# Transformer layer: gated convolutions, neighbourhood attention, cross attention and an MLP

A Trainium2 kernel in Tile, and a series of changes to it. Each change is traced through the code, then its result is given.

The kernel normalises a 512 by 1024 input and passes it through long and short gated convolutions and windowed attention, then through cross attention and an MLP. Most large matrix products run as three matmuls in `mm3`, on operands that ScalarE rounds to a high part and VectorE or GpSimd reduces to a low remainder. TensorE accumulates in two groups of four PSUM banks, tagged `mm` and `aux`; ScalarE and VectorE move the results to SBUF, and SyncE loads weights and stages spectra and values through DRAM. Waits between engines follow from which instruction reads or writes which tile, and a slot passes to the next tile of its tag only when every access of the earlier tile is done.

## The inputs

The reference program's inputs, by name, type and shape:

~~~text
x: float32 [1, 512, 1024]
mem: float32 [1, 256, 1024]
norm_gains: float32 [1, 6, 1024]
mem_norm: float32 [1, 1024]
w_in: float32 [1, 1024, 7680]
gate_bias: float32 [1, 3, 1024]
hy_short_w: float32 [1, 3, 1536]
hy_w1: float32 [1, 33, 64]
hy_b1: float32 [1, 64]
hy_w2: float32 [1, 64, 64]
hy_b2: float32 [1, 64]
hy_w3: float32 [1, 64, 2048]
hy_freq: float32 [1, 2, 64]
hy_bias: float32 [1, 2, 512]
na_rpb: float32 [1, 8, 15, 31]
sc_conv_w: float32 [1, 3, 512]
w_branch: float32 [1, 3, 512, 1024]
w_out: float32 [1, 1024, 1024]
xa_wq: float32 [1, 1024, 1024]
xa_wkv: float32 [1, 1024, 2048]
xa_wo: float32 [1, 1024, 1024]
ffn_up: float32 [1, 1024, 5632]
ffn_conv: float32 [1, 3, 5632]
ffn_down: float32 [1, 2816, 1024]
~~~

## The kernel

This version passes the check below. Parts that the changes do not touch are left out, as marked.

~~~python
from contextlib import ExitStack
from itertools import islice
import concourse.bass as bass
from concourse import mybir
F32 = mybir.dt.float32
F32R = mybir.dt.float32r
ACT = mybir.ActivationFunctionType
ALU = mybir.AluOpType
AX = mybir.AxisListType
PSUM = bass.MemoryType.PSUM
P = 128
L = 512
D = 1024
M = 256
KD = D // P
CH = 512
FF = 2816
KF = FF // P
EPS = 1e-6
PI = 3.1415925
GM = 0
GB = GM + 8
HYW = GB + 24
SCW = HYW + 36
FFW = SCW + 12
NCOL = FFW + 132
def f(ap):
    return ap.bitcast(F32)
def rev(ap):
    pat = [list(q) for q in ap.ap]
    step, n = pat[-1]
    pat[-1] = [-step, n]
    return bass.AP(ap.tensor, ap.offset + (n - 1) * step, pat)
def shaped(ap, offset, *dims):
    return bass.AP(ap.tensor, ap.offset + offset, [list(ap.ap[0])] + [list(q) for q in dims])
class Trunk:
    def __init__(self, ctx, tc, d, dump=None):
        self.ctx, self.tc, self.nc, self.d = ctx, tc, tc.nc, d
        self.dump = dump or (lambda *a: None)
        self.little = ctx.enter_context(tc.tile_pool(name="little", bufs=1))
        self.base = ctx.enter_context(tc.tile_pool(name="base", bufs=1))
        self.dram = ctx.enter_context(tc.tile_pool(name="scratch", bufs=1, space=bass.MemoryType.DRAM))
        self.psum = ctx.enter_context(tc.tile_pool(name="psum", bufs=1, space=PSUM))
    def pool(self, name, **kw):
        return self.tc.tile_pool(name=name, bufs=1, reuse_waits="tile", **kw)
    def mm_bank(self):
        return self.psum.tile([P, 512], F32, tag="mm", bufs=4, name="mm")
    def aux_bank(self):
        return self.psum.tile([P, 512], F32, tag="aux", bufs=4, name="aux")
    def tmp(self, tag, shape=(P, 512), bufs=2, dtype=F32):
        return self.little.tile(list(shape), dtype, tag=tag, bufs=bufs, name=tag)
    def high(self, out, in_, scale=1.0):
        self.nc.scalar.activation(out=out, in_=in_, func=ACT.Copy, bias=0.0, scale=scale)
    def low(self, out, in_, high, eng=None):
        (eng or self.nc.vector).tensor_tensor(out=out, in0=in_, in1=f(high), op=ALU.subtract)
    def split(self, out_h, out_l, in_, eng=None):
        self.high(out_h, in_)
        self.low(out_l, in_, out_h, eng)
    def mm3(self, out, a, b, first, last):
        (ah, al), (bh, bl) = a, b
        mm = self.nc.tensor.matmul
        mm(out, ah, bh, start=first, stop=False)
        mm(out, ah, bl, start=False, stop=False)
        mm(out, al, bh, start=False, stop=last)
    def block(self, src):
        h = self.base.tile([P, 1024], F32R, tag="wh", bufs=4, name="wh")
        lo = self.base.tile([P, 1024], F32R, tag="wl", bufs=4, name="wl")
        self.load_split(h[:], lo[:], src)
        return h, lo
    def block_parts(self, src):
        raw, h, lo = (self.base.tile([P, 1024], t, tag=tag, bufs=n, name=tag) for tag, t, n in
                      (("wr", F32, 3), ("wh", F32R, 4), ("wl", F32R, 4)))
        for c in self.HALVES:
            self.nc.sync.dma_start(out=raw[:, c], in_=src[:, c])
            self.split(h[:, c], lo[:, c], raw[:, c])
            yield h, lo
    def load_raw(self, src):
        raw = self.base.tile([P, 1024], F32, tag="wr", bufs=3, name="wr")
        self.nc.sync.dma_start(out=raw[:], in_=src)
        return raw
    def load_split(self, h, lo, src, eng=None):
        self.split(h, lo, self.load_raw(src)[:], eng)
    def colvec(self, c):
        return self.cols[:, c : c + 1]
    WARM = 10
    def first_constants(self):
        nc, b = self.nc, self.little
        self.ones = b.tile([P, P], F32, name="ones")
        nc.vector.memset(self.ones[:], 1.0)
        ps = self.aux_bank()
        for i in range(self.WARM):
            nc.tensor.matmul(ps[:, :P], self.ones[:], self.ones[:], start=i == 0, stop=i == self.WARM - 1)
        self.gain0 = b.tile([P, KD], F32, name="gain0")
        nc.sync.dma_start(out=self.gain0[:], in_=self.d["gain0"])
    def constants(self):
        nc, b, d = self.nc, self.little, self.d
        self.cols = b.tile([P, NCOL], F32, name="cols")
        nc.sync.dma_start(out=self.cols[:], in_=d["cols"])
        self.ident = b.tile([P, P], F32, name="ident")
        nc.sync.dma_start(out=self.ident[:], in_=d["ident"])
        self.eps = b.tile([P, 33], F32, name="eps")
        nc.vector.memset(self.eps[:, 0:1], EPS)
    def rstd(self, ssq, n):
        nc, v = self.nc, self.nc.vector
        m, q, r = (self.tmp("rstd" + s, (P, 4), bufs=2)[:, :n] for s in "mqr")
        v.tensor_scalar(out=m, in0=ssq, scalar1=1.0 / D, scalar2=EPS, op0=ALU.mult, op1=ALU.add)
        nc.scalar.activation(out=q, in_=m, func=ACT.Sqrt)
        v.reciprocal(out=r, in_=q)
        v.tensor_tensor(out=q, in0=r, in1=r, op=ALU.mult)
        v.tensor_tensor(out=q, in0=q, in1=m, op=ALU.mult)
        v.tensor_scalar(out=q, in0=q, scalar1=-0.5, scalar2=1.5, op0=ALU.mult, op1=ALU.add)
        v.tensor_tensor(out=r, in0=r, in1=q, op=ALU.mult)
        return r
    def token_squares(self, tot, n):
        ps = self.aux_bank()
        nt, last = n // P, len(tot) - 1
        for j in range(nt):
            for i, t in enumerate(tot):
                self.nc.tensor.matmul(ps[:, j : j + 1], t[:, j * P : (j + 1) * P], self.ones[:, 0:1],
                                      start=j == i == 0, stop=j == nt - 1 and i == last)
        return ps
    def token_rstd(self, pool, ssq, n):
        nc = self.nc
        nt = n // P
        r = self.rstd(ssq[:, :nt], nt)
        bc = self.aux_bank()
        dg = pool.tile([P, nt, P], F32, name="diag")
        nc.vector.tensor_tensor(out=dg[:], in0=shaped(self.ident[:], 0, [0, nt], [1, P]), in1=shaped(r, 0, [1, nt], [0, P]),
                                op=ALU.mult)
        nc.tensor.matmul(bc[:, :n], self.ones[:], dg[:].rearrange("p a b -> p (a b)"), start=True, stop=True)
        return bc, r
    def load_feature(self, pool, src, n, k):
        raw = pool.tile([P, n], F32, tag="nc_raw", bufs=KD, name="nc_raw")
        self.nc.sync.dma_start(out=raw[:], in_=src[:, k, :])
        return raw
    def squares(self, pool, raw, n, tot, square, add):
        sq = pool.tile([P, n], F32, tag="nc_sq", bufs=4, name="nc_sq")
        if square is self.nc.scalar:
            square.activation(out=sq[:], in_=raw[:], func=ACT.Square)
        else:
            square.tensor_tensor(out=sq[:], in0=raw[:], in1=raw[:], op=ALU.mult)
        if tot is not None:
            add.tensor_tensor(out=sq[:], in0=sq[:], in1=tot[:], op=ALU.add)
        return sq
    def normed(self, pool, keep, raw, bc, n, gcol, name):
        t = pool.tile([P, n], F32, tag="nc_sq", bufs=4, name="nc_t")
        self.nc.vector.scalar_tensor_tensor(out=t[:], in0=raw[:], scalar=self.colvec(gcol), in1=bc, op0=ALU.mult, op1=ALU.mult)
        h = keep.tile([P, n], F32R, tag=name + "h", bufs=KD, name=name + "h")
        lo = keep.tile([P, n], F32R, tag=name + "l", bufs=KD, name=name + "l")
        self.split(h[:], lo[:], t[:])
        return h, lo
    def norm_columns(self, pool, src, n, gcol, name, keep, out):
        raws, tot = [], None
        for k in range(KD):
            raws.append(self.load_feature(pool, src, n, k))
            tot = self.squares(pool, raws[k], n, tot, self.nc.scalar, self.nc.vector)
        yield
        bc, _ = self.token_rstd(pool, self.token_squares([tot[:]], n), n)
        out += zip(*[self.normed(pool, keep, raws[k], bc[:, :n], n, gcol + k, name) for k in range(KD)])
        yield
    def open_input(self, pn, pf, keep, ahead, small):
        nc = self.nc
        eh, el, raws = [], [], []
        def feature():
            k = len(raws)
            raws.append(self.load_feature(pn, self.d["xt"], L, k))
            g = self.gain0[:, k : k + 1]
            h = pf.tile([P, L], F32R, tag="h" + "ab"[k // 4], bufs=4, name="eh")
            lo = pf.tile([P, L], F32R, tag="l" + "ab"[k // 4], bufs=4, name="el")
            self.high(h[:], raws[k][:], g)
            nc.vector.scalar_tensor_tensor(out=lo[:], in0=raws[k][:], scalar=g, in1=f(h[:]), op0=ALU.mult, op1=ALU.subtract)
            eh.append(h)
            el.append(lo)
        banks = [self.mm_bank() for _ in range(4)]
        ws = []
        def part(b, ks):
            h, lo = ws[b]
            for k in ks:
                c = slice(k * P, (k + 1) * P)
                self.mm3(banks[b][:], (h[:, c], lo[:, c]), (eh[k][:], el[k][:]), k == 0, k == KD - 1)
        first = self.block_parts(ahead[0])
        feature()
        ws.append(next(first))
        feature()
        next(first)
        feature()
        ws.append(self.block(ahead[1]))
        feature()
        ws.append(self.block(ahead[2]))
        for k in range(4, KD):
            feature()
        small()
        self.constants()
        ws.append(self.block(ahead[3]))
        part(0, range(4))
        part(1, range(4))
        part(2, range(4))
        sine = self.filter_net(pf, self.hy)
        next(sine)
        for k in range(4, KD):
            for b in range(3):
                part(b, (k,))
        wide = [pf.tile([P, 1024], F32, tag="w3" + n, bufs=1, name="sq") for n in "ab"]
        sq = [pn.tile([P, L], F32, tag="nc_sq", bufs=4, name="nc_sq")[:] for _ in range(4)] + [t[:, c] for t in wide for c in self.HALVES]
        for k in range(KD):
            nc.scalar.activation(out=sq[k], in_=raws[k][:], func=ACT.Square)
        next(sine)
        ssq = self.token_squares(sq, L)
        part(3, range(4))
        bc, r = self.token_rstd(pn, ssq, L)
        part(3, range(4, KD))
        self.token_scale = pf.tile([P, P], F32, name="token_scale")
        nc.vector.tensor_copy(out=self.token_scale[:, 0:4], in_=r)
        scale = pf.tile([P, L], F32, name="scale")
        self.high(scale[:], bc[:])
        def scaled(b):
            t = self.tap() if b == 3 else pf.tile([P, L], F32, tag="scaled", bufs=3, name="scaled")
            nc.vector.tensor_tensor(out=t[:], in0=banks[b][:], in1=scale[:], op=ALU.mult)
            return t
        def norm(k):
            t = pn.tile([P, L], F32, tag="nc_sq", bufs=4, name="nc_t")
            nc.vector.scalar_tensor_tensor(out=t[:], in0=raws[k][:], scalar=self.gain0[:, k : k + 1], in1=scale[:],
                                           op0=ALU.mult, op1=ALU.mult)
            h = keep.tile([P, L], F32R, tag="xh", bufs=KD, name="xh")
            lo = keep.tile([P, L], F32R, tag="xl", bufs=KD, name="xl")
            self.split(h[:], lo[:], t[:])
            return h, lo
        return (eh, el), scaled, norm, sine
    def tap(self):
        return self.ht.tile([P, L], F32, tag="tap", bufs=1, name="tap")
    def project(self, src, x, n=L):
        h, lo = self.block(src) if isinstance(src, bass.AP) else src
        ps = self.mm_bank()
        for k in range(KD):
            c = slice(k * P, (k + 1) * P)
            self.mm3(ps[:, :n], (h[:, c], lo[:, c]), (x[0][k][:], x[1][k][:]), k == 0, k == KD - 1)
        return ps
    def projections(self, srcs, x):
        srcs = iter(srcs)
        ws = [self.block(src) for src in islice(srcs, 2)]
        yield
        while ws:
            ws += [self.block(src) for src in islice(srcs, 1)]
            yield self.project(ws.pop(0), x)
    def conv3(self, out, ps, col, spare=False):
        nc = self.nc
        w0, w1, w2 = col
        nc.scalar.activation(out=out, in_=ps, func=ACT.Copy, bias=0.0, scale=self.colvec(w1))
        nc.vector.scalar_tensor_tensor(
            out=out[:, 1:L], in0=ps[:, 0 : L - 1], scalar=self.colvec(w0), in1=out[:, 1:L], op0=ALU.mult, op1=ALU.add
        )
        if spare:
            t = self.tap()
            self.high(t[:, 1:L], ps[:, 1:L], self.colvec(w2))
            nc.gpsimd.tensor_tensor(out=out[:, 0 : L - 1], in0=out[:, 0 : L - 1], in1=t[:, 1:L], op=ALU.add)
        else:
            nc.vector.scalar_tensor_tensor(
                out=out[:, 0 : L - 1], in0=ps[:, 1:L], scalar=self.colvec(w2), in1=out[:, 0 : L - 1], op0=ALU.mult, op1=ALU.add
            )
    def sine(self, pool, ps, rows, bcol, fcol):
        nc, v = self.nc, self.nc.vector
        a, t, n = (pool.tile([P, CH], F32, tag=tag, bufs=b, name=tag)[:rows, :] for tag, b in (("hfa", 2), ("hfb", 2), ("dec", 2)))
# ... lines 263 to 273 left out
    def filter_small(self, pool):
        d = self.d
        self.small = pool.tile([P, 64], F32, name="hysmall")
        self.z = pool.tile([P, CH], F32, tag="dec", bufs=2, name="z")
        self.w12 = pool.tile([33, 64], F32, name="w1"), pool.tile([64, P], F32, name="w2")
        for out, n in ((self.small[:, 0:4], "small"), (self.w12[0][:], "w1"), (self.w12[1][:], "w2")):
            self.nc.sync.dma_start(out=out, in_=d["hy_" + n])
        self.nc.sync.dma_start(out=self.z[:33, :], in_=d["z"])
    def filter_net(self, pool, keep):
# ... lines 283 to 292 left out
        hs = keep.tile([P, L], F32, tag="vx2", bufs=4, name="h2s")[:].bitcast(F32R)
# ... lines 294 to 296 left out
    def filter_mats(self, pool):
        nc, d = self.nc, self.d
        mats = {}
        for n in ("cos", "sin"):
            h, lo = (pool.tile([P, 1024], F32R, name=n + s) for s in "hl")
            for c in self.HALVES:
                raw = pool.tile([P, CH], F32, tag="kt", bufs=4, name="raw")
                nc.sync.dma_start(out=raw[:], in_=d["hy_" + n][:, c])
                self.split(h[:, c], lo[:, c], raw[:], nc.gpsimd)
            mats[n] = tuple(q[:].rearrange("p (a b) -> p a b", a=4) for q in (h, lo))
        self.kd = self.dram.tile([2, 2, P, 8, 256], F32, name="kd")
        return mats
    def filter_taps(self, pool, hs, o):
        nc, d = self.nc, self.d
        w3a, w3b = (pool.tile([P, 1024], F32R, tag="w3" + n, bufs=1, name="w3" + n) for n in "ab")
        raw = self.load_raw(d["hy_w3"][o])
        w3 = pool.tile([P, 1024], F32, tag="w3", bufs=1, name="w3")
# ... lines 314 to 317 left out
        bias = self.mats.tile([1, CH], F32, tag="od", bufs=2, name="hybias")
        nc.sync.dma_start(out=bias[:], in_=d["hy_bias"][:, o, :])
        ab = {}
        for t in range(4):
            dec = pool.tile([P, CH], F32, tag="dec", bufs=2, name="dec")
            nc.sync.dma_start(out=dec[:], in_=d["decay"][:, t, :])
            part = []
            for i, n in enumerate("ab"):
# ... lines 326 to 330 left out
                e = pool.tile([P, CH], F32, tag="hf" + n, bufs=2, name="hf")
# ... lines 332 to 337 left out
            for n, s in zip("ab", part):
                h = pool.tile([P, CH], F32R, tag="h" + n, bufs=4, name="h" + n)
                lo = pool.tile([P, CH], F32R, tag="l" + n, bufs=4, name="l" + n)
# ... lines 341 to 343 left out
    PLACES = ((0, 1), (6, 3), (4, 5), (2, 7))
    def spectra(self, pool, mats, ab, o):
        nc = self.nc
        half = slice(0, P), slice(P, 2 * P)
        for ri, (n, m) in enumerate((("a", "cos"), ("b", "sin"))):
            def product(tiles, fs):
                ps = self.aux_bank()
                for t in tiles:
                    self.mm3(ps[:], tuple(q[:, t, fs] for q in mats[m]), ab[n, t], t == tiles[0], t == tiles[-1])
                return ps
            four, two = product((0,), half[0]), product((1,), half[0])
            odd = [product((2, 3), half[ft]) for ft in range(2)]
            plus, minus = (pool.tile([P, CH], F32, tag="od", bufs=2, name="od") for _ in range(2))
            self.high(minus[:], two[:])
            nc.vector.tensor_tensor(out=plus[:], in0=four[:], in1=minus[:], op=ALU.add)
            nc.vector.tensor_tensor(out=minus[:], in0=four[:], in1=minus[:], op=ALU.subtract)
            for ft, ev in enumerate((plus, minus)):
                for side in range(2):
                    k = pool.tile([P, CH], F32, tag="kt", bufs=4, name="kt")
                    if not ri:
                        nc.vector.tensor_tensor(out=k[:], in0=ev[:], in1=odd[ft][:], op=ALU.subtract if side else ALU.add)
                    elif not side:
                        nc.vector.scalar_tensor_tensor(out=k[:], in0=odd[ft][:], scalar=-1.0, in1=ev[:], op0=ALU.mult, op1=ALU.subtract)
                    else:
                        nc.vector.tensor_tensor(out=k[:], in0=odd[ft][:], in1=ev[:], op=ALU.subtract)
                    nc.sync.dma_start(out=self.kd[o, :, :, self.PLACES[2 * side + ft][ri], :].rearrange("c p x -> p c x"),
                                      in_=k[:].rearrange("p (a b) -> p a b", a=2))
            yield
    def hyena_consts(self, pool):
        nc, d = self.nc, self.d
        self.waves = {}
        raws = [pool.tile([P, 2048], F32, tag="ab", bufs=2, name="raw") for _ in range(2)]
        for i, n in enumerate(("f", "e", "o")):
            raw = raws[i % 2][:, i // 2 * 1024 : (i // 2 + 1) * 1024]
            nc.sync.dma_start(out=raw, in_=d["hy_" + n])
            h, lo = (pool.tile([P, 1024], F32R, name="wave" + n + q) for q in "hl")
            self.split(h[:], lo[:], raw, nc.gpsimd if i else None)
            self.waves[n] = (h, lo)
    def hyena_project(self, pool, blk, got):
        t = pool.tile([P, L], F32, tag="vx%d" % (blk // 4), bufs=4, name="vx")
        self.conv3(t[:], got[:], [HYW + tap * 12 + blk for tap in range(3)], blk not in (0, 1, 4, 5))
        return t
    def conv_in(self, pool, v):
        nc = self.nc
        sh, sl = (pool.tile([P, 4, 256], F32R, tag="s" + q, bufs=1, name="s" + q) for q in "hl")
        for i in range(2):
            tr = self.aux_bank()
            for r in range(4):
                nc.tensor.transpose(tr[:, r * P : (r + 1) * P], shaped(v[i][:], r, [4, P]), self.ident[:])
            cs = slice(i * P, (i + 1) * P)
            t3 = tr[:].rearrange("p (a b) -> p a b", a=4)
            self.split(sh[:, :, cs], sl[:, :, cs], t3)
        return sh, sl
    def conv_forward(self, pool, c, o, folded):
        nc, v = self.nc, self.nc.vector
        sh, sl = folded
        k = pool.tile([P, 8, 256], F32, tag="kst", bufs=1, name="kst")
        for i in range(2):
            nc.sync.dma_start(out=k[:, 4 * i : 4 * i + 4], in_=self.kd[o, c, :, 4 * i : 4 * i + 4])
        wh, wl = self.waves["f"]
        def sums(r):
            ps = self.aux_bank()
            for cs in range(2):
                w = slice((2 * r + cs) * P, (2 * r + cs + 1) * P)
                self.mm3(ps[:, cs * 256 : (cs + 1) * 256], (wh[:, w], wl[:, w]), (sh[:, r, :], sl[:, r, :]), cs == 0, cs == 1)
            return ps
        even, odd, plus = (pool.tile([P, 1024], F32, tag="fly" + q, bufs=1, name="fly") for q in "eop")
        for out, r in ((even, 0), (odd, 1)):
            low, high = out[:, 0:512], out[:, 512:1024]
            far = sums(r + 2)
            self.high(low, far[:])
            near = sums(r)
            if r:
                high = shaped(out[:], 768, [-256, 2], [1, 256])
                v.tensor_tensor(out=high, in0=near[:].rearrange("p (a b) -> p a b", a=2), in1=low.rearrange("p (a b) -> p a b", a=2),
                                op=ALU.subtract)
            else:
                v.tensor_tensor(out=high, in0=near[:], in1=low, op=ALU.subtract)
            v.tensor_tensor(out=low, in0=near[:], in1=low, op=ALU.add)
        v.tensor_tensor(out=plus[:], in0=even[:], in1=odd[:], op=ALU.add)
        v.tensor_tensor(out=even[:], in0=even[:], in1=odd[:], op=ALU.subtract)
        minus = even
        a, b = (pool.tile([P, 2048], F32, tag="ab", bufs=2, name="ab") for _ in range(2))
        kf = k[:].rearrange("p a b -> p (a b)")
        v.tensor_tensor(out=a[:, 0:1024], in0=plus[:], in1=kf[:, 0:1024], op=ALU.mult)
        v.tensor_tensor(out=a[:, 1024:2048], in0=minus[:], in1=kf[:, 1024:2048], op=ALU.mult)
        v.tensor_tensor(out=shaped(b[:], 0, [512, 2], [256, 2], [1, 256]), in0=shaped(plus[:], 0, [512, 2], [256, 2], [1, 256]),
                        in1=shaped(kf, 256, [1536, 2], [-256, 2], [1, 256]), op=ALU.mult)
        v.tensor_tensor(out=shaped(b[:], 1024, [256, 4], [1, 256]), in0=shaped(minus[:], 0, [256, 4], [1, 256]),
                        in1=shaped(kf, 1280, [-256, 4], [1, 256]), op=ALU.mult)
        for t, op, eng in ((a, ALU.add, v), (b, ALU.subtract, nc.gpsimd)):
            def part(i, step):
                return shaped(t[:], 256 * i, [256 * step, 2], [1, 256])
            eng.tensor_tensor(out=part(0, 4), in0=part(0, 4), in1=part(1, 4), op=op)
            eng.tensor_tensor(out=part(6, -4), in0=part(6, -4), in1=part(3, 4), op=op)
            eng.tensor_tensor(out=part(1, 2), in0=part(0, 6), in1=part(4, -2), op=ALU.add)
            eng.tensor_tensor(out=part(5, 2), in0=part(0, 6), in1=part(4, -2), op=ALU.subtract)
        return a, b
    def conv_split(self, pool, y):
        out = []
        for t, q in zip(y, "cs"):
            h, lo = (self.products.tile([P, 4, 256], F32R, tag="y" + q + s, bufs=1, name="y" + q + s) for s in "hl")
            self.split(h[:], lo[:], shaped(t[:], 256, [512, 4], [1, 256]))
            out.append((h, lo))
        return out
    def conv_back(self, y, gate):
        nc = self.nc
        for i in range(2):
            uw = self.aux_bank()
            for n, q in enumerate("eo"):
                for m in range(4):
                    ft, cs = m // 2, m % 2
                    part, c = 2 * n + ft, slice(i * P, (i + 1) * P)
                    fs = slice(m * 256, (m + 1) * 256)
                    self.mm3(uw[:, n * 256 : (n + 1) * 256], tuple(t[:, part, c] for t in y[cs]), tuple(t[:, fs] for t in self.waves[q]),
                             n == 0 and m == 0, n == 1 and m == 3)
            g = shaped(gate[i][:], 0, [1, 2], [2, 256])
            nc.vector.tensor_tensor(out=g, in0=uw[:].rearrange("p (a b) -> p a b", a=2), in1=g, op=ALU.mult)
    def short_conv(self, pool, banks, i, out):
        nc = self.nc
        cg = pool.tile([P, L], F32, tag="scg", bufs=1, name="scg")
        self.high(cg[:], next(banks)[:])
        yield
        cx = pool.tile([P, L], F32, tag="scx", bufs=1, name="scx")
        nc.vector.tensor_tensor(out=cx[:], in0=next(banks)[:], in1=cg[:], op=ALU.mult)
        t = pool.tile([P, L], F32, tag="sct", bufs=1, name="sct")
        self.conv3(t[:], cx[:], [SCW + tap * 4 + i for tap in range(3)])
        yield
        y = pool.tile([P, L], F32, tag="yc", bufs=4, name="yc")
# ... lines 473 to 475 left out
    BASES = (0, 8, 24, 32)
    def values(self, pool, x, ws):
        nc = self.nc
        banks = [self.mm_bank() for _ in range(4)]
        for kp in range(4):
            h, lo = ws[kp]
            for kk in range(2):
                k = 2 * kp + kk
                c = slice(kk * 512, (kk + 1) * 512)
                for j in range(4):
                    js = slice(j * P, (j + 1) * P)
                    self.mm3(banks[j][:], tuple(x[s][k][:, js] for s in range(2)), (h[:, c], lo[:, c]), k == 0, k == KD - 1)
        self.vd = self.dram.tile([8, 64, CH], F32, name="vd")
        for j in range(4):
            t = pool.tile([P, CH], F32, tag="scaled", bufs=3, name="vraw")
            self.high(t[:], banks[j][:], self.token_scale[:, j : j + 1])
            nc.sync.dma_start(out=self.vd[2 * j : 2 * j + 2], in_=t[:])
    def value_tiles(self, pool):
        v = {}
        for b in range(4):
            for j in range(2):
                t = pool.tile([P, CH], F32, tag="v", bufs=8, name="v")
                self.nc.sync.dma_start(out=t[:], in_=self.vd[4 * j : 4 * j + 4, self.BASES[b] : self.BASES[b] + 32, :])
                v[b, j] = t
        return v
    def natten(self, pool, yp, x, between):
        nc, d = self.nc, self.d
        mask = pool.tile([P, 4, 32], F32, name="mask")
        nc.sync.dma_start(out=mask[:, 0:3], in_=d["na_mask"])
        v = self.value_tiles(pool)
        out, heads, weights, turned = [], {}, {}, {}
        for step in range(18):
            h, bp = step // 2, step % 2
            if step < 16:
                if not step:
                    heads[0], heads[1] = self.na_project(pool, 0, x)
                if step % 4 == 2 and step < 12:
                    heads[h + 1], heads[h + 2] = self.na_project(pool, step // 4 + 1, x)
                weights[step] = self.na_weights(pool, h, bp, heads[h], mask)
            if step >= 2:
                h, bp = (step - 2) // 2, step % 2
                if step % 4 == 2:
                    po = self.aux_bank()
                self.na_values(h, bp, turned.pop(step - 2), v, po)
                if step % 4 == 1:
                    hi, lo = (yp.tile([P, L], F32R, tag="yb" + q, bufs=4, name="yb" + q) for q in "hl")
                    src = shaped(po[:], 7 * 16 + 15, [128, 4], [-16, 8], [-1, 16])
                    nat = [[16, 4], [64, 8], [1, 16]]
                    self.high(shaped(hi[:], 0, *nat), src)
                    self.low(shaped(lo[:], 0, *nat), src, shaped(hi[:], 0, *nat))
                    out.append((hi[:], lo[:]))
            if 1 <= step < 17:
                turned[step - 1] = self.na_turn(pool, weights.pop(step - 1), step % 2)
            next(between, None)
        return out
    def na_project(self, pool, hp, x):
        nc, d = self.nc, self.d
        pq = self.project(d["w_in"][12 + hp], x)
        pk = self.project(d["w_in"][16 + hp], x)
        out = []
        for e in range(2):
            own, oth = slice(64 * e, 64 * e + 64), slice(64 - 64 * e, 128 - 64 * e)
            qa = pool.tile([P, L], F32R, tag="qa", bufs=4, name="qa")
            src = shaped(pq[own, :], 7 * 64 + 15, [16, 4], [-64, 8], [-1, 16])
            self.high(qa[own, :].rearrange("p (b r c) -> p b r c", b=4, r=8), src)
            self.low(qa[oth, :].rearrange("p (b r c) -> p b r c", b=4, r=8), src,
                     qa[own, :].rearrange("p (b r c) -> p b r c", b=4, r=8))
            ka = pool.tile([P, L], F32R, tag="ka", bufs=4, name="ka")
            kb = pool.tile([P, L], F32R, tag="kb", bufs=3, name="kb")
            self.high(ka[own, :], pk[own, :])
            self.low(ka[oth, :], pk[own, :], ka[own, :])
            nc.sync.dma_start(out=f(kb[oth, :]), in_=f(ka[own, :]))
            nc.sync.dma_start(out=f(kb[own, :]), in_=f(ka[oth, :]))
            out.append([qa, ka, kb, None])
        return out
    def na_weights(self, pool, h, bp, head, mask):
        nc, d = self.nc, self.d
        qa, ka, kb, gm = head
        if gm is None:
            g = pool.tile([P, 8, 48], F32, tag="rpb", bufs=1, name="rpb")
            src = bass.AP(d["na_rpb"].tensor, d["na_rpb"].offset + h * 16 * 720, [[48, 8], [720, 16], [1, 384]])
            nc.sync.dma_start(out=g[:].rearrange("p r x -> p (r x)"), in_=src)
            gm = head[3] = []
            for i, x0 in enumerate((16, 8, 0)):
                t = pool.tile([P, 8, 32], F32, tag="gm", bufs=4, name="gm")
                nc.gpsimd.tensor_tensor(out=t[:], in0=g[:, :, x0 : x0 + 32], in1=shaped(mask[:], 32 * i, [0, 8], [1, 32]),
                                        op=ALU.add)
                gm.append(t)
        ps = self.aux_bank()
        for i in range(2):
            b = 2 * bp + i
            q = qa[:, b * P : (b + 1) * P]
            o = ps[:, i * 256 : (i + 1) * 256]
            nc.tensor.matmul(o, q, shaped(ka[:], self.BASES[b], [64, 8], [1, 32]), start=i == 0, stop=False)
            nc.tensor.matmul(o, q, shaped(kb[:], self.BASES[b], [64, 8], [1, 32]), start=False, stop=i == 1)
        s = pool.tile([P, 2, 256], F32, tag="nas", bufs=3, name="nas")
        for i in range(2):
            b = 2 * bp + i
            nc.vector.scalar_tensor_tensor(
                out=s[:, i, :].rearrange("p (r c) -> p r c", r=8),
                in0=ps[:, i * 256 : (i + 1) * 256].rearrange("p (r c) -> p r c", r=8),
                scalar=0.125, in1=gm[(0, 1, 1, 2)[b]][:], op0=ALU.mult, op1=ALU.add,
            )
        self.softmax(pool, s, s, 1.0)
        return s
    def na_turn(self, pool, s, way):
        nc = self.nc
        tr = self.aux_bank()
        for i in range(4):
            nc.tensor.transpose(tr[:, i * P : (i + 1) * P], s[:, i // 2, (i % 2) * P : (i % 2 + 1) * P], self.ident[:])
        pt = pool.tile([P, 512], F32, tag="npt", bufs=2, name="npt")
        (self.high if way else nc.vector.tensor_copy)(pt[:], tr[:])
        return pt
    def na_values(self, h, bp, pt, v, po):
        e = h % 2
        for i in range(2):
            b = 2 * bp + i
            for j in range(2):
                self.nc.tensor.matmul(
                    po[64 * e : 64 * e + 64, b * P : (b + 1) * P], v[b, j][:, h * 64 : (h + 1) * 64],
                    pt[:, (2 * i + j) * P : (2 * i + j + 1) * P],
                    start=b == 0 and j == 0, stop=b == 3 and j == 1,
                )
    def softmax(self, pool, out, s, scale):
        nc = self.nc
        nm, sm, rs = (self.tmp("smx" + q, (P, 2), bufs=4) for q in "msr")
        nc.vector.tensor_reduce(out=nm[:], in_=s[:], axis=AX.X, op=ALU.max, negate=True)
        if scale != 1.0:
            nc.vector.tensor_scalar(out=nm[:], in0=nm[:], scalar1=scale, scalar2=None, op0=ALU.mult)
        for i in range(2):
            nc.scalar.activation(out=out[:, i, :], in_=s[:, i, :], func=ACT.Exp, bias=nm[:, i : i + 1], scale=scale,
                                 accum_out=sm[:, i : i + 1])
        nc.vector.reciprocal(out=rs[:], in_=sm[:])
        for i in range(2):
            nc.vector.tensor_scalar(out=out[:, i, :], in0=out[:, i, :], scalar1=rs[:, i : i + 1], scalar2=1.0,
                                    op0=ALU.mult, op1=ALU.mult)
    def split_tiles(self, pool, name, ys):
        out = []
        for y in ys:
            h, lo = (pool.tile([P, L], F32R, tag=name + q, bufs=4, name=name + q) for q in "hl")
            self.split(h[:], lo[:], y[:])
            out.append((h[:], lo[:]))
        return out
    def gate(self, pool, b, dt, x, tag, bufs):
        g = pool.tile([P, L], F32, tag=tag, bufs=bufs, name=tag)
        ps = self.project(self.d["w_in"][36 + 8 * b + dt], x)
        self.nc.scalar.activation(out=g[:], in_=ps[:], func=ACT.Sigmoid, bias=self.colvec(GB + 8 * b + dt), scale=1.0)
        return g
    def branch(self, w, i, y):
        ps = self.mm_bank()
        for k in range(4):
            c = slice(i * 512 + k * P, i * 512 + (k + 1) * P)
            self.mm3(ps[:], (w[0][:, c], w[1][:, c]), y[k], k == 0, k == 3)
        return ps
    BESIDE = 14
# ... lines 631 to 655 left out
    def merge_last(self, mp, dp, first, yb):
# ... lines 657 to 660 left out
        for i in range(2):
# ... lines 662 to 664 left out
            h, lo = (mp.tile([P, L], F32R, tag="m" + q, bufs=KD, name="m" + q) for q in "hl")
# ... lines 666 to 694 left out
    def wide_blocks(self, pool, n):
        return [[pool.tile([P, 1024], F32R, tag="wres" + q, bufs=n, name="wres") for q in "hl"] for _ in range(n)]
    def gain(self, i):
        g = self.res.tile([P, D], F32, tag="gb", bufs=2, name="gb")
        self.nc.sync.dma_start(out=g[:], in_=self.d["gains"][i].partition_broadcast(P))
        return g
    def square_sum(self, acc, in_, junk):
        self.nc.scalar.activation(out=junk, in_=in_, func=ACT.Square, accum_out=acc)
    def rstd_sqrt(self, ssq, rest=None):
        nc, v = self.nc, self.nc.vector
        bias = self.eps[:, 0:1]
# ... lines 706 to 719 left out
    HALVES = (slice(0, 512), slice(512, 1024))
    def norms(self, j, banks, gain, gain2):
        nc, x = self.nc, self.xr[j]
        acc = self.tmp("ssqp", (P, 2), bufs=4)
        t = self.res.tile([P, D], F32, tag="nt", bufs=2, name="nt")
# ... lines 725 to 739 left out
    def turn_tile(self, j, t, ht):
        js = slice((j % 2) * P, (j % 2 + 1) * P)
        h, lo = (t[:, j // 2] for t in ht)
        for q in range(2):
            tr = self.aux_bank()
            for k in range(4):
                c = q * 512 + k * P
                self.nc.tensor.transpose(tr[:, k * P : (k + 1) * P], t[:, c : c + P], self.ident[:])
            t3 = tr[:].rearrange("p (a b) -> p a b", a=4)
            self.split(h[:, 4 * q : 4 * q + 4, js], lo[:, 4 * q : 4 * q + 4, js], t3)
    def halves(self, pool, name):
        return [pool.tile([P, 2, KD, 256], F32R, tag=name + q, bufs=1, name=name + q) for q in "hl"]
    def project_half(self, ps, w, ht, i):
        for k in range(KD):
            c = slice(k * P, (k + 1) * P)
            self.mm3(ps[:, i * 256 : (i + 1) * 256], tuple(q[:, c] for q in w), tuple(q[:, i, k, :] for q in ht),
                     i == 0 and k == 0, i == 1 and k == KD - 1)
    def project_all(self, ps, w, ht):
        for k in range(KD):
            c = slice(k * P, (k + 1) * P)
            self.mm3(ps[:], tuple(q[:, c] for q in w), tuple(q[:, :, k, :] for q in ht), k == 0, k == KD - 1)
    def keys(self, kv, mem, tiles):
        km = []
        for kt in tiles:
            ps = self.project(self.d["xa_wk"][kt], mem, M)
            h, lo = (kv.tile([P, M], F32R, tag="km" + q, bufs=KD, name="km") for q in "hl")
            self.split(h[:], lo[:], ps[:, :M])
            km.append((h[:], lo[:]))
        return km
# ... lines 769 to 781 left out
    def query(self, pool, ht, kt):
        w = self.block(self.d["xa_wq"][kt])
        ps = self.mm_bank()
        self.project_all(ps, w, ht)
        h, lo = (pool.tile([P, L], F32R, tag="qo" + s, bufs=10, name="xq") for s in "hl")
        self.split(h[:], lo[:], ps[:])
        return h, lo
    def scores(self, pool, h, q, km):
        out = []
        for tp in range(2):
# ... lines 792 to 798 left out
            s = pool.tile([P, 2, 256], F32, tag="xas", bufs=4, name="xas")
# ... lines 800 to 802 left out
    def turn_scores(self, pool, ss):
        pt = []
        for j in range(2):
            tr = self.aux_bank()
            for i in range(4):
                self.nc.tensor.transpose(tr[:, i * P : (i + 1) * P], ss[i // 2][:, i % 2, j * P : (j + 1) * P], self.ident[:])
            hi, lo = (pool.tile([P, L], F32R, tag="pt" + s, bufs=2, name="pt") for s in "hl")
            self.split(hi[:], lo[:], tr[:])
            pt.append((hi[:], lo[:]))
        return pt
    def attended(self, pool, h, pt, vm):
        out = []
        for v in range(2):
            c = slice(h * 256 + v * P, h * 256 + (v + 1) * P)
            ps = self.mm_bank()
            for j in range(2):
                self.mm3(ps[:], tuple(s[:, c] for s in vm[j]), pt[j], j == 0, j == 1)
            hi, lo = (pool.tile([P, L], F32R, tag="qo" + s, bufs=10, name="o") for s in "hl")
            self.split(hi[:], lo[:], ps[:])
            out.append((hi, lo))
        return out
    AHEAD = 4
    def mlp_up(self, tp, ap, ht, last):
# ... lines 826 to 837 left out
        for n, c in enumerate(order):
# ... lines 839 to 846 left out
            u = tp.tile([P, L], F32, tag="u%d" % val, bufs=2, name="u")
# ... lines 848 to 851 left out
            else:
                nc.vector.tensor_tensor(out=u[:], in0=u[:], in1=g[:], op=ALU.mult)
                h, lo = (ap.tile([P, L], F32R, tag="act" + q, bufs=KF, name="act") for q in "hl")
# ... lines 855 to 857 left out
    LATE = 6
    def mlp_down(self, yp, act):
# ... lines 860 to 862 left out
        ys = [[yp.tile([P, 512], F32, tag="y0", bufs=8, name="y0") for _ in range(4)] for _ in range(2)]
        for n in range(2):
            banks = [self.mm_bank() for _ in range(4)]
            ws = []
            def one(j, k):
                c = slice((k % 2) * 512, (k % 2 + 1) * 512)
                js = slice(j * P, (j + 1) * P)
                self.mm3(banks[j][:], tuple(q[:, js] for q in act[k]), tuple(q[:, c] for q in ws[k // 2]), k == 0, k == KF - 1)
# ... lines 871 to 877 left out
            for j in range(4):
                for k in range(KF - late, KF):
                    one(j, k)
                junk = yp.tile([P, 512], F32, tag="y1", bufs=2, name="y1")
# ... lines 882 to 892 left out
    def go(self):
        tc, nc, d = self.tc, self.nc, self.d
        right, left = ExitStack(), ExitStack()
        def on_right(name):
            return right.enter_context(self.pool(name, side="right"))
        def on_left(name):
            return left.enter_context(self.pool(name))
# ... lines 900 to 904 left out
        def column(i, ps):
            vx[i] = self.hyena_project(hy, i, ps)
# ... lines 907 to 928 left out
            def columns():
                column(next(blocks), next(banks))
# ... lines 931 to 952 left out
        def beside():
            for i in (10, 11):
                columns()
                yield
            for i in range(4):
                yield from self.short_conv(sc, banks, i, yc)
# ... lines 959 to 1000 left out
        for j in range(4):
            t = self.res.tile([P, D], F32, tag="xr", bufs=4, name="xr")
# ... lines 1003 to 1021 left out
        vm = [tuple(kv.tile([P, D], F32R, name="vm%d%s" % (j, q)) for q in "hl") for j in range(2)]
# ... lines 1023 to 1054 left out
def host(a):
# ... lines 1056 to 1059 left out
    def fcols(w):
        k, n = w.shape
        return c(w.reshape(k // P, P, n // P, P).transpose(2, 1, 0, 3).reshape(n // P, P, k))
    def trows(w):
        k, n = w.shape
        return c(w.reshape(k // 256, 2, P, n // 512, 512).transpose(3, 0, 2, 1, 4).reshape(n // 512, k // 256, P, 1024))
    def vec(v):
        return v.reshape(-1, P).T
# ... lines 1068 to 1127 left out
    ins["na_mask"] = c(np.tile(np.stack(mask, axis=1), (8, 1, 1)))
    ins["ident"] = np.eye(P, dtype=f32)
    return ins
def kernel(**inputs):
# ... lines 1132 to 1137 left out
    d = {n: nc.dram_tensor("in_" + n, v.shape, F32, kind="ExternalInput").ap() for n, v in arrays.items()}
    d["out"] = nc.dram_tensor("out", (L, D), F32, kind="ExternalOutput").ap()
# ... lines 1140 to 1144 left out
~~~

## The check

Each version is built for the chip and then run in the instruction-level simulator with its race detector on. The run must end, and the outputs must be finite and agree with the reference within bounds. A version can fail by a data race (a PSUM bank conflict among them), a semaphore race, a deadlock, NaN or inf, wrong values, a read of memory that it has not written, or a refusal by the build. The simulator fills memory that was never written with NaN and refuses most reads of bytes that still belong to an earlier tile. Tile gives a tile its slot at its first write; tiles of one tag take their slots in the order in which the code first writes them, while other ready work may be reordered; a deadlock over slots is found when the kernel is built.

## Change 1, to the kernel above

~~~diff
--- before.py
+++ after.py
@@ -495,7 +495,8 @@
         for b in range(4):
             for j in range(2):
                 t = pool.tile([P, CH], F32, tag="v", bufs=8, name="v")
-                self.nc.sync.dma_start(out=t[:], in_=self.vd[4 * j : 4 * j + 4, self.BASES[b] : self.BASES[b] + 32, :])
+                c = self.BASES[b] + 16 * j
+                self.nc.sync.dma_start(out=t[:], in_=self.vd[:, c : c + 16, :].rearrange("r c x -> c r x"))
                 v[b, j] = t
         return v
     def natten(self, pool, yp, x, between):
~~~

The change makes `value_tiles` load each `v[b, j]` as sixteen columns of all eight rows of `self.vd`, column-major, instead of four rows of thirty-two columns. Two things are to be checked: whether the rearranged source fills all 128 partitions of `t` in the order of its dims, and whether the partition order of `v[b, j]` equals the key order of the columns of `s` that `na_turn` transposes.

The slice `self.vd[:, c : c + 16, :]` holds 8 rows and 16 columns, and `rearrange("r c x -> c r x")` walks it as 16 by 8 runs of 512 floats. That makes 128 runs for the 128 partitions of `t`, so the tile is filled. Partition p receives column `BASES[b] + 16 * j + p // 8` of row `p % 8`.

`na_weights` reads the keys as `[64, 8], [1, 32]` and writes `s` as `"p (r c) -> p r c"`, so position q is row `q // 32`, column `q % 32` of the window. `na_turn` transposes 128 positions at a time. Partition p of half j in `pt` is therefore row `4j + p // 32`, column `p % 32`.

`na_values` contracts `v[b, j]` with `pt` partition by partition. At j = 0, p = 1 the weight of row 0, column 1 multiplies the value of row 1, column 0. The two orders meet only at p = 0 of half 0 and p = 127 of half 1, so 254 of 256 keys carry another key's value. The sums are finite and wrong.

Verdict: it gives wrong values.

Result: the version gave wrong values.

~~~text
output 0 (1, 512, 1024): relative error 1.666e-01 (under 2e-2 is asked for); farthest at (0, 242, 688): -3.3717663288116455 for -1.5425928831100464
~~~

## Change 2, to the kernel above

~~~diff
--- before.py
+++ after.py
@@ -571,10 +571,11 @@
         s = pool.tile([P, 2, 256], F32, tag="nas", bufs=3, name="nas")
         for i in range(2):
             b = 2 * bp + i
+            turned = [1, 32], [32, 8]
             nc.vector.scalar_tensor_tensor(
-                out=s[:, i, :].rearrange("p (r c) -> p r c", r=8),
-                in0=ps[:, i * 256 : (i + 1) * 256].rearrange("p (r c) -> p r c", r=8),
-                scalar=0.125, in1=gm[(0, 1, 1, 2)[b]][:], op0=ALU.mult, op1=ALU.add,
+                out=s[:, i, :].rearrange("p (c r) -> p c r", r=8),
+                in0=shaped(ps[:], i * 256, *turned), scalar=0.125,
+                in1=shaped(gm[(0, 1, 1, 2)[b]][:], 0, *turned), op0=ALU.mult, op1=ALU.add,
             )
         self.softmax(pool, s, s, 1.0)
         return s
~~~

The change makes `na_weights` write the scaled and biased scores into `s` with key columns outermost and key rows innermost. Two things are to be checked: whether the key order along `s` equals the partition order of the `v[b, j]` tiles that `na_values` multiplies by, and whether the patterns on `ps`, `gm` and `s` name the same key at each position.

The new output view `"p (c r) -> p c r"` with `r=8` puts position q of `s` at key column `q // 8` and key row `q % 8`. `na_turn` cuts `s` into halves of 128 positions, so partition p of half j in `pt` is column `16j + p // 8`, row `p % 8`. `value_tiles` still loads `self.vd[4 * j : 4 * j + 4, ...]` with 32 columns, so partition p of `v[b, j]` is row `4j + p // 32`, column `p % 32`. Half 0 of the weights covers all eight rows of 16 columns, while `v[b, 0]` holds four rows of 32 columns.

The three patterns agree among themselves. `[1, 32], [32, 8]` on `ps` and on `gm` reads element `32r + c` for column c and row r, which is the key written at `8c + r`. Each score meets its own bias, and `softmax` takes its maximum and sum over all 256 keys in any order.

The weights are therefore correct but permuted. `na_values` multiplies partition by partition: at j = 0, p = 1 the weight of row 1, column 0 meets the value of row 0, column 1. Only two of the 256 keys pair rightly, so the output is finite and wrong.

Verdict: it gives wrong values.

Result: the version gave wrong values.

~~~text
output 0 (1, 512, 1024): relative error 1.673e-01 (under 2e-2 is asked for); farthest at (0, 246, 234): 0.09511005878448486 for 2.02219820022583
~~~

## Change 3, to the kernel above

~~~diff
--- before.py
+++ after.py
@@ -58,10 +58,10 @@
         self.low(out_l, in_, out_h, eng)
     def mm3(self, out, a, b, first, last):
         (ah, al), (bh, bl) = a, b
-        mm = self.nc.tensor.matmul
-        mm(out, ah, bh, start=first, stop=False)
-        mm(out, ah, bl, start=False, stop=False)
-        mm(out, al, bh, start=False, stop=last)
+        terms = (ah, bh), (ah, bl), (al, bh)
+        for i, (a, b) in enumerate(terms):
+            for c in (slice(0, 64), slice(64, P)):
+                self.nc.tensor.matmul(out, a[c], b[c], start=first and not i and not c.start, stop=last and i == 2 and c.start == 64)
     def block(self, src):
         h = self.base.tile([P, 1024], F32R, tag="wh", bufs=4, name="wh")
         lo = self.base.tile([P, 1024], F32R, tag="wl", bufs=4, name="wl")
~~~

The change splits each of the three matmuls in `mm3` into two, over partitions 0 to 63 and 64 to 127 of both operands. Two things are to be checked: whether matmuls on the two row halves never write the bank of `out` at the same time, and whether the `start` and `stop` flags make all six products add into one sum.

`a[c]` and `b[c]` start at partition 0 for `slice(0, 64)` and at partition 64 for `slice(64, P)`, so the two matmuls of a pair use different row tiles of the array. Both write the same `out`. In the first call, from `part(0, range(4))`, that is `banks[0][:]`: 128 partitions by 512 fp32 columns, a whole 2 KiB bank in all four quadrants.

Both stand on TensorE's queue, and nothing in the loop makes the second wait for the first. The Trainium skill's "TensorE: Matmul & The Clock Gate" states that small-K matmuls on distinct row groups run concurrently, about 4 ns apart. Its "PSUM — Partial Sum Buffer" states that two row tiles of one tiling mode writing one bank and quadrant collide, as error 1004 from four columns up. The very first pair, on the high parts with k = 0, writes `banks[0]` from both tiles at once.

The flags count correctly: `start` is true for one of the six products, the first, and `stop` for the last. They would form one sum, but they order nothing, so the race stands, on the chip too.

Verdict: it fails with a data race.

Result: the version failed with a data race.

~~~text
PsumBankConflict: PSUM bank conflict (core 0): PE WRITE(mm_93) and the earlier PE WRITE(mm_93) both use PSUM bank 4, partitions 0-31, and nothing orders them: the earlier instruction is PE instruction #11 and engine PE is only synchronized with PE instructions through #0. PSUM collision: two Tensor Engine matmuls from different row tiles (stationary operands at SBUF partitions 0 and 64, tiling mode 64x128) write the same PSUM bank quadrant (partitions 0-127 and 0-127) without ordering. The PE array runs different row tiles of one tiling mode concurrently; on trn2 this is NRT error 1004 (PSUM_COLLISION) at 4 or more fp32 columns per matmul and silently wrong sums at 1-2 columns. Order the two with a semaphore wait, or put them on different banks. (neuron-cc's scheduler fences such pairs, in a pass concourse does not run; Tile serializes the accesses to each PSUM bank.)
[cut]
~~~

## Change 4, to the kernel above

~~~diff
--- before.py
+++ after.py
@@ -200,19 +200,19 @@
         for k in range(4, KD):
             for b in range(3):
                 part(b, (k,))
-        wide = [pf.tile([P, 1024], F32, tag="w3" + n, bufs=1, name="sq") for n in "ab"]
-        sq = [pn.tile([P, L], F32, tag="nc_sq", bufs=4, name="nc_sq")[:] for _ in range(4)] + [t[:, c] for t in wide for c in self.HALVES]
+        tot = None
         for k in range(KD):
-            nc.scalar.activation(out=sq[k], in_=raws[k][:], func=ACT.Square)
+            tot = self.squares(pn, raws[k], L, tot, nc.scalar, nc.vector)
+        part(3, range(4))
+        ssq = self.token_squares([tot[:]], L)
+        part(3, range(4, 6))
+        bc, r = self.token_rstd(pn, ssq, L)
+        part(3, range(6, KD))
         next(sine)
-        ssq = self.token_squares(sq, L)
-        part(3, range(4))
-        bc, r = self.token_rstd(pn, ssq, L)
-        part(3, range(4, KD))
+        scale = pf.tile([P, L], F32, name="scale")
+        nc.vector.tensor_copy(out=scale[:], in_=bc[:])
         self.token_scale = pf.tile([P, P], F32, name="token_scale")
         nc.vector.tensor_copy(out=self.token_scale[:, 0:4], in_=r)
-        scale = pf.tile([P, L], F32, name="scale")
-        self.high(scale[:], bc[:])
         def scaled(b):
             t = self.tap() if b == 3 else pf.tile([P, L], F32, tag="scaled", bufs=3, name="scaled")
             nc.vector.tensor_tensor(out=t[:], in0=banks[b][:], in1=scale[:], op=ALU.mult)
~~~

The change sums the squares in `open_input` through `squares` into one `tot`, copies `scale` on VectorE, and moves the second `next(sine)` and the `part(3, ...)` calls. Two things are to be checked: whether the four `nc_sq` slots suffice for the running chain of squares, and whether `bc` and `r` keep their contents until they are copied after `next(sine)`.

Each `squares` call takes one `nc_sq` tile, so eight tiles pass through four slots. ScalarE writes tile k, VectorE adds `tot` into it, and call k + 1 reads it once more. Tile k + 4 needs its slot three calls after that read, and the read depends on no tile after k + 1, so the chain always advances. The last `tot` already sums all eight feature blocks. `token_squares([tot[:]], L)` reads it in four matmuls, one column each, with one `start` clearing the bank's bits for all four columns.

`bc` is an `aux` bank that one matmul fills across 512 columns, and `r` is a `rstdr` tile. Their slots pass on only after all their accesses, the two `tensor_copy` reads included, so nothing that `next(sine)` allocates can overwrite them. Those copies write `scale` and `token_scale`, each under its own name in `pf`. They wait on the matmul into `bc` and on the `rstd` chain, not on work from `sine`, so no circle forms.

`part(3, ...)` still covers k = 0 to 7 in order in `banks[3]`, with `start` at 0 and `stop` at 7.

Verdict: it passes the check.

Result: the version passed the check.

## Change 5, on top of change 4

~~~diff
--- before.py
+++ after.py
@@ -87,6 +87,7 @@
         nc, b = self.nc, self.little
         self.ones = b.tile([P, P], F32, name="ones")
         nc.vector.memset(self.ones[:], 1.0)
+        self.high(self.aux_bank()[:, 0:8], self.ones[:, 0:8])
         ps = self.aux_bank()
         for i in range(self.WARM):
             nc.tensor.matmul(ps[:, :P], self.ones[:], self.ones[:], start=i == 0, stop=i == self.WARM - 1)
@@ -431,13 +432,13 @@
                         in1=shaped(kf, 256, [1536, 2], [-256, 2], [1, 256]), op=ALU.mult)
         v.tensor_tensor(out=shaped(b[:], 1024, [256, 4], [1, 256]), in0=shaped(minus[:], 0, [256, 4], [1, 256]),
                         in1=shaped(kf, 1280, [-256, 4], [1, 256]), op=ALU.mult)
-        for t, op, eng in ((a, ALU.add, v), (b, ALU.subtract, nc.gpsimd)):
+        for t, op in ((a, ALU.add), (b, ALU.subtract)):
             def part(i, step):
                 return shaped(t[:], 256 * i, [256 * step, 2], [1, 256])
-            eng.tensor_tensor(out=part(0, 4), in0=part(0, 4), in1=part(1, 4), op=op)
-            eng.tensor_tensor(out=part(6, -4), in0=part(6, -4), in1=part(3, 4), op=op)
-            eng.tensor_tensor(out=part(1, 2), in0=part(0, 6), in1=part(4, -2), op=ALU.add)
-            eng.tensor_tensor(out=part(5, 2), in0=part(0, 6), in1=part(4, -2), op=ALU.subtract)
+            v.tensor_tensor(out=part(0, 4), in0=part(0, 4), in1=part(1, 4), op=op)
+            v.tensor_tensor(out=part(6, -4), in0=part(6, -4), in1=part(3, 4), op=op)
+            v.tensor_tensor(out=part(1, 2), in0=part(0, 6), in1=part(4, -2), op=ALU.add)
+            v.tensor_tensor(out=part(5, 2), in0=part(0, 6), in1=part(4, -2), op=ALU.subtract)
         return a, b
     def conv_split(self, pool, y):
         out = []
@@ -495,29 +496,29 @@
         for b in range(4):
             for j in range(2):
                 t = pool.tile([P, CH], F32, tag="v", bufs=8, name="v")
-                self.nc.sync.dma_start(out=t[:], in_=self.vd[4 * j : 4 * j + 4, self.BASES[b] : self.BASES[b] + 32, :])
+                c = self.BASES[b] + 16 * j
+                self.nc.sync.dma_start(out=t[:], in_=self.vd[:, c : c + 16, :].rearrange("r c x -> c r x"))
                 v[b, j] = t
         return v
     def natten(self, pool, yp, x, between):
         nc, d = self.nc, self.d
         mask = pool.tile([P, 4, 32], F32, name="mask")
         nc.sync.dma_start(out=mask[:, 0:3], in_=d["na_mask"])
-        v = self.value_tiles(pool)
-        out, heads, weights, turned = [], {}, {}, {}
-        for step in range(18):
-            h, bp = step // 2, step % 2
+        out, heads, weights, turned, v = [], {}, {}, {}, None
+        for step in range(19):
+            h, bp = 2 * (step // 4) + step % 2, step // 2 % 2
             if step < 16:
-                if not step:
-                    heads[0], heads[1] = self.na_project(pool, 0, x)
-                if step % 4 == 2 and step < 12:
-                    heads[h + 1], heads[h + 2] = self.na_project(pool, step // 4 + 1, x)
+                if step % 4 == 2 and step < 12 or not step:
+                    hp = (step + 2) // 4
+                    heads[2 * hp], heads[2 * hp + 1] = self.na_project(pool, hp, x)
                 weights[step] = self.na_weights(pool, h, bp, heads[h], mask)
-            if step >= 2:
-                h, bp = (step - 2) // 2, step % 2
-                if step % 4 == 2:
+                v = v or self.value_tiles(pool)
+            if step >= 3 and step % 2:
+                first = step - 3
+                if not first % 4:
                     po = self.aux_bank()
-                self.na_values(h, bp, turned.pop(step - 2), v, po)
-                if step % 4 == 1:
+                self.na_values(2 * (first // 4), first // 2 % 2, [turned.pop(first + e) for e in range(2)], v, po)
+                if first % 4:
                     hi, lo = (yp.tile([P, L], F32R, tag="yb" + q, bufs=4, name="yb" + q) for q in "hl")
                     src = shaped(po[:], 7 * 16 + 15, [128, 4], [-16, 8], [-1, 16])
                     nat = [[16, 4], [64, 8], [1, 16]]
@@ -583,19 +584,19 @@
         tr = self.aux_bank()
         for i in range(4):
             nc.tensor.transpose(tr[:, i * P : (i + 1) * P], s[:, i // 2, (i % 2) * P : (i % 2 + 1) * P], self.ident[:])
-        pt = pool.tile([P, 512], F32, tag="npt", bufs=2, name="npt")
+        pt = pool.tile([P, 512], F32, tag="npt", bufs=3, name="npt")
         (self.high if way else nc.vector.tensor_copy)(pt[:], tr[:])
         return pt
-    def na_values(self, h, bp, pt, v, po):
-        e = h % 2
+    def na_values(self, h, bp, pts, v, po):
         for i in range(2):
             b = 2 * bp + i
             for j in range(2):
-                self.nc.tensor.matmul(
-                    po[64 * e : 64 * e + 64, b * P : (b + 1) * P], v[b, j][:, h * 64 : (h + 1) * 64],
-                    pt[:, (2 * i + j) * P : (2 * i + j + 1) * P],
-                    start=b == 0 and j == 0, stop=b == 3 and j == 1,
-                )
+                for e, pt in enumerate(pts):
+                    self.nc.tensor.matmul(
+                        po[64 * e : 64 * e + 64, b * P : (b + 1) * P], v[b, j][:, (h + e) * 64 : (h + e + 1) * 64],
+                        pt[:, (2 * i + j) * P : (2 * i + j + 1) * P],
+                        start=b == 0 and j == 0, stop=b == 3 and j == 1,
+                    )
     def softmax(self, pool, out, s, scale):
         nc = self.nc
         nm, sm, rs = (self.tmp("smx" + q, (P, 2), bufs=4) for q in "msr")
~~~

The change interleaves two heads in `natten`, loads `v` column-major and later, moves the GpSimd butterfly to VectorE, and adds an early ScalarE copy. Two things are to be checked: whether the partition order of `v[b, j]` equals the key order in which `na_weights` writes `s`, and whether the slots of `gm`, `kb` and `npt` suffice for two heads in progress.

`value_tiles` now reads `self.vd[:, c : c + 16, :]` as `"r c x -> c r x"`, so partition p of `v[b, j]` is column `16j + p // 8`, row `p % 8` of the window. `na_weights` still writes `s` as `"p (r c) -> p r c"`. After `na_turn`, partition p of half j is row `4j + p // 32`, column `p % 32`. `na_values` contracts over partitions, so at j = 0, p = 1 the weight of row 0, column 1 meets the value of row 1, column 0. Only p = 0 of half 0 and p = 127 of half 1 agree.

Steps 0 to 3 run heads 0, 1, 0, 1. Of the four `gm` slots, head 0 takes three and head 1 the fourth. Head 1's second tile follows head 0's first, done in step 0; its third follows head 1's own first, last read for b = 0 in step 1, before step 3 needs it. With three `kb` slots, head 3's tile waits for head 0's, whose last matmul in step 2 needs nothing of head 3. At most two of three `npt` tiles are pending.

The slots suffice, but 254 of 256 keys take a wrong value, so the output is wrong.

Verdict: it gives wrong values.

Result: the version gave wrong values.

~~~text
output 0 (1, 512, 1024): relative error 1.666e-01 (under 2e-2 is asked for); farthest at (0, 242, 688): -3.371767044067383 for -1.5425928831100464
~~~

## Change 6, on top of change 4

~~~diff
--- before.py
+++ after.py
@@ -87,6 +87,7 @@
         nc, b = self.nc, self.little
         self.ones = b.tile([P, P], F32, name="ones")
         nc.vector.memset(self.ones[:], 1.0)
+        self.high(self.aux_bank()[:, 0:8], self.ones[:, 0:8])
         ps = self.aux_bank()
         for i in range(self.WARM):
             nc.tensor.matmul(ps[:, :P], self.ones[:], self.ones[:], start=i == 0, stop=i == self.WARM - 1)
@@ -431,13 +432,13 @@
                         in1=shaped(kf, 256, [1536, 2], [-256, 2], [1, 256]), op=ALU.mult)
         v.tensor_tensor(out=shaped(b[:], 1024, [256, 4], [1, 256]), in0=shaped(minus[:], 0, [256, 4], [1, 256]),
                         in1=shaped(kf, 1280, [-256, 4], [1, 256]), op=ALU.mult)
-        for t, op, eng in ((a, ALU.add, v), (b, ALU.subtract, nc.gpsimd)):
+        for t, op in ((a, ALU.add), (b, ALU.subtract)):
             def part(i, step):
                 return shaped(t[:], 256 * i, [256 * step, 2], [1, 256])
-            eng.tensor_tensor(out=part(0, 4), in0=part(0, 4), in1=part(1, 4), op=op)
-            eng.tensor_tensor(out=part(6, -4), in0=part(6, -4), in1=part(3, 4), op=op)
-            eng.tensor_tensor(out=part(1, 2), in0=part(0, 6), in1=part(4, -2), op=ALU.add)
-            eng.tensor_tensor(out=part(5, 2), in0=part(0, 6), in1=part(4, -2), op=ALU.subtract)
+            v.tensor_tensor(out=part(0, 4), in0=part(0, 4), in1=part(1, 4), op=op)
+            v.tensor_tensor(out=part(6, -4), in0=part(6, -4), in1=part(3, 4), op=op)
+            v.tensor_tensor(out=part(1, 2), in0=part(0, 6), in1=part(4, -2), op=ALU.add)
+            v.tensor_tensor(out=part(5, 2), in0=part(0, 6), in1=part(4, -2), op=ALU.subtract)
         return a, b
     def conv_split(self, pool, y):
         out = []
@@ -502,22 +503,21 @@
         nc, d = self.nc, self.d
         mask = pool.tile([P, 4, 32], F32, name="mask")
         nc.sync.dma_start(out=mask[:, 0:3], in_=d["na_mask"])
-        v = self.value_tiles(pool)
-        out, heads, weights, turned = [], {}, {}, {}
-        for step in range(18):
-            h, bp = step // 2, step % 2
+        out, heads, weights, turned, v = [], {}, {}, {}, None
+        for step in range(19):
+            h, bp = 2 * (step // 4) + step % 2, step // 2 % 2
             if step < 16:
-                if not step:
-                    heads[0], heads[1] = self.na_project(pool, 0, x)
-                if step % 4 == 2 and step < 12:
-                    heads[h + 1], heads[h + 2] = self.na_project(pool, step // 4 + 1, x)
+                if step % 4 == 2 and step < 12 or not step:
+                    hp = (step + 2) // 4
+                    heads[2 * hp], heads[2 * hp + 1] = self.na_project(pool, hp, x)
                 weights[step] = self.na_weights(pool, h, bp, heads[h], mask)
-            if step >= 2:
-                h, bp = (step - 2) // 2, step % 2
-                if step % 4 == 2:
+                v = v or self.value_tiles(pool)
+            if step >= 3 and step % 2:
+                first = step - 3
+                if not first % 4:
                     po = self.aux_bank()
-                self.na_values(h, bp, turned.pop(step - 2), v, po)
-                if step % 4 == 1:
+                self.na_values(2 * (first // 4), first // 2 % 2, [turned.pop(first + e) for e in range(2)], v, po)
+                if first % 4:
                     hi, lo = (yp.tile([P, L], F32R, tag="yb" + q, bufs=4, name="yb" + q) for q in "hl")
                     src = shaped(po[:], 7 * 16 + 15, [128, 4], [-16, 8], [-1, 16])
                     nat = [[16, 4], [64, 8], [1, 16]]
@@ -571,10 +571,11 @@
         s = pool.tile([P, 2, 256], F32, tag="nas", bufs=3, name="nas")
         for i in range(2):
             b = 2 * bp + i
+            turned = [1, 32], [32, 8]
             nc.vector.scalar_tensor_tensor(
-                out=s[:, i, :].rearrange("p (r c) -> p r c", r=8),
-                in0=ps[:, i * 256 : (i + 1) * 256].rearrange("p (r c) -> p r c", r=8),
-                scalar=0.125, in1=gm[(0, 1, 1, 2)[b]][:], op0=ALU.mult, op1=ALU.add,
+                out=s[:, i, :].rearrange("p (c r) -> p c r", r=8),
+                in0=shaped(ps[:], i * 256, *turned), scalar=0.125,
+                in1=shaped(gm[(0, 1, 1, 2)[b]][:], 0, *turned), op0=ALU.mult, op1=ALU.add,
             )
         self.softmax(pool, s, s, 1.0)
         return s
@@ -583,19 +584,19 @@
         tr = self.aux_bank()
         for i in range(4):
             nc.tensor.transpose(tr[:, i * P : (i + 1) * P], s[:, i // 2, (i % 2) * P : (i % 2 + 1) * P], self.ident[:])
-        pt = pool.tile([P, 512], F32, tag="npt", bufs=2, name="npt")
+        pt = pool.tile([P, 512], F32, tag="npt", bufs=3, name="npt")
         (self.high if way else nc.vector.tensor_copy)(pt[:], tr[:])
         return pt
-    def na_values(self, h, bp, pt, v, po):
-        e = h % 2
+    def na_values(self, h, bp, pts, v, po):
         for i in range(2):
             b = 2 * bp + i
             for j in range(2):
-                self.nc.tensor.matmul(
-                    po[64 * e : 64 * e + 64, b * P : (b + 1) * P], v[b, j][:, h * 64 : (h + 1) * 64],
-                    pt[:, (2 * i + j) * P : (2 * i + j + 1) * P],
-                    start=b == 0 and j == 0, stop=b == 3 and j == 1,
-                )
+                for e, pt in enumerate(pts):
+                    self.nc.tensor.matmul(
+                        po[64 * e : 64 * e + 64, b * P : (b + 1) * P], v[b, j][:, (h + e) * 64 : (h + e + 1) * 64],
+                        pt[:, (2 * i + j) * P : (2 * i + j + 1) * P],
+                        start=b == 0 and j == 0, stop=b == 3 and j == 1,
+                    )
     def softmax(self, pool, out, s, scale):
         nc = self.nc
         nm, sm, rs = (self.tmp("smx" + q, (P, 2), bufs=4) for q in "msr")
~~~

The change interleaves two heads in `natten`, writes `s` column-major in `na_weights`, loads `v` later, moves the GpSimd butterfly to VectorE, and adds an early ScalarE copy. Two things are to be checked: whether the slots of `gm`, `kb` and `npt` suffice for two heads in progress, and whether the key order of `s` equals the partition order of the tiles from `value_tiles`.

Steps 0 to 3 run heads 0, 1, 0, 1. Each head writes three `gm` tiles into four slots: head 1's second follows head 0's first, last read for b = 0 in step 0, and its third follows head 1's own first, last read for b = 0 in step 1. The third tile's own use, for b = 3, is in step 3. `kb` has three slots; head 3's tile waits for head 0's, whose last matmul in step 2 does not depend on head 3. `na_values` in step 3 pops `turned` 0 and 1 before `na_turn` adds 2, so at most two of three `npt` slots are pending. All three tags suffice.

`na_weights` now writes `s` as `"p (c r) -> p c r"`, so after `na_turn` partition p of half j is column `16j + p // 8`, row `p % 8`. `value_tiles` still loads `self.vd[4 * j : 4 * j + 4, ...]` with 32 columns: partition p is row `4j + p // 32`, column `p % 32`.

At j = 0, p = 1 the weight of row 1, column 0 multiplies the value of row 0, column 1. Only two of 256 keys pair rightly, so the attention sums are finite and wrong.

Verdict: it gives wrong values.

Result: the version gave wrong values.

~~~text
output 0 (1, 512, 1024): relative error 1.673e-01 (under 2e-2 is asked for); farthest at (0, 246, 234): 0.09511083364486694 for 2.02219820022583
~~~
